# A change to a kernel

A Trainium2 kernel in Tile. Each change is traced through the code before it is run; then its result is given, and at the end why.

## The inputs

From the reference program:

~~~python
D_MODEL = 1024
BATCH = 1
SEQ = 256
DEPTH = 2
PLE_DIM = 256
D_FF = 2816
D_RNN = D_MODEL
RNN_BLOCKS = 16
RNN_BW = D_RNN // RNN_BLOCKS
CONV_W = 4
RG_C = 8.0
N_HEADS = 8
HEAD_DIM = 128
D_ATTN = N_HEADS * HEAD_DIM
Q_BLOCK = 128
N_IN = 2 * D_RNN + 3 * D_ATTN + N_HEADS + 2 * D_MODEL
EPS = 1e-6
GRID_W = 64
CTX_LEN = 256
CONV_WIDTH = 31
CONV_PAD = (CONV_WIDTH - 1) // 2
N_Q_HEADS = 16
N_KV_HEADS = 4
HEAD_DIM_2 = 64
WINDOW = 128
BLOCK = 128
ROPE_BASE = 10000.0
NORM_EPS = 1e-6
N_MOD = 9
N_CONV_LAYERS = (DEPTH + 1) // 2
N_ATTN_LAYERS = DEPTH // 2
Q_DIM = N_Q_HEADS * HEAD_DIM_2
KV_DIM = N_KV_HEADS * HEAD_DIM_2
_drawn_inputs = setup_inputs
def setup_inputs(seed=0):
    out = dict(first_inputs(seed))
    for name, value in second_inputs(seed + 1).items():
        if name != "x":
            out[name + "_2"] = value
    return out
def setup_inputs(seed=0):
    import zlib
    import numpy as np
    out = dict(_drawn_inputs(seed))
    spreads = {}
    factors = {'merge_b': 8.0,
     'rg_ba': 24.613,
     'rg_bx': 8.0,
     'q_norm': 5.802,
     'k_norm': 6.455,
     'ple_norm': 4.62,
     'ple_b_gate': 8.0,
     'conv_pw1_b_2': 8.0,
     'conv_dw_b_2': 5.441,
     'conv_ln_g_2': 2.688,
     'conv_ln_b_2': 7.131,
     'conv_pw2_b_2': 4.57,
     'attn_sink_2': 8.0}
    for name, (base, spread) in spreads.items():
        noise = np.random.default_rng([zlib.crc32(name.encode()), seed]).standard_normal(out[name].shape)
        drawn = base * np.exp(spread * noise) if base else spread * noise
        out[name] = __import__('jax').numpy.asarray(drawn.astype(out[name].dtype))
    for name, factor in factors.items():
        out[name] = (out[name] * factor).astype(out[name].dtype)
    return out
~~~

## The kernel

This version passes the check below. Parts that the changes do not touch are left out, as marked.

~~~python
import math
from contextlib import ExitStack, nullcontext
import numpy as np
import concourse.bass as bass
from concourse import mybir
from concourse._compat import with_exitstack
F32 = mybir.dt.float32
F32R = mybir.dt.float32r
BF16 = mybir.dt.bfloat16
AF = mybir.ActivationFunctionType
ALU = mybir.AluOpType
AX = mybir.AxisListType
PSUM = bass.MemoryType.PSUM
P = 128
D = 1024
KT = 8
S = 256
FF = 2816
FT = 22
EPS = 1e-6
NEG = -1.0e30
RG_C = 8.0
CONVW = 31
CPAD = 15
NPE = 12
BG_IN = 2.2
BG_OUT = 2.6
BG_PLE = 3.0
BG_X = 18.0
ADA_X = 0
ADA_J = 4
WARM = 14
BG_0 = 8.0
RPS = 2
ADA_F = 3
AHEAD = 8
LATE = (7, 8)
NT256 = 6
NT512 = 4
WB = 5
NBIG = 13
ULEN = S + 2 * CPAD
_VSPEC = []
for _l in range(2):
    _VSPEC += [
        (f"ffn1_norm{_l}", 8), (f"mix_norm{_l}", 8), (f"merge_b{_l}", 16), (f"conv_w{_l}", 32),
        (f"conv_b{_l}", 8), (f"rg_ba{_l}", 8), (f"rg_bx{_l}", 8), (f"q_norm{_l}", 1),
        (f"k_norm{_l}", 1), (f"f_b{_l}", 1), (f"ffn2_norm{_l}", 8), (f"ple_norm{_l}", 8),
        (f"ple_b{_l}", 8),
    ]
_VSPEC += [("lam", 16), ("final_norm", 8), ("final_g", 8), ("c", 8), ("c_ctx", 8)]
_VSPEC += [(f"norm_g{_l}", 24) for _l in range(2)]
_VSPEC += [("pw1_b", 16), ("dw_w", 248), ("dw_b", 8), ("ln_g", 8), ("ln_b", 8), ("pw2_b", 8), ("sink", 16)]
_VSPEC += [(f"ada_b{_l}", 72) for _l in range(2)]
VOFF = {}
NV = 0
for _n, _w in _VSPEC:
    VOFF[_n] = (NV, _w)
    NV += _w
NVS = VOFF["ada_b0"][0]
_CSPEC = [("ident", 128), ("tri", 128), ("triT", 128), ("sel", 32), ("oneh", 8), ("rot", 128), ("cos", 256), ("sin", 256)]
COFF = {}
NC_ = 0
for _n, _w in _CSPEC:
    COFF[_n] = (NC_, _w)
    NC_ += _w
def _constants():
    c = np.zeros((P, NC_), np.float32)
    def put(n, a):
        o, w = COFF[n]
        c[: a.shape[0], o : o + w] = a
    i = np.arange(P)
    put("ident", np.eye(P, dtype=np.float32))
    put("tri", np.where(i[None, :] <= i[:, None], 0.0, NEG).astype(np.float32))
    put("triT", np.where(i[:, None] <= i[None, :], 0.0, NEG).astype(np.float32))
    d = i % 64
    half = (d // 16) % 2
    partner = np.where(half == 0, i + 16, i - 16)
    rot = np.zeros((P, P), np.float32)
    rot[partner, i] = 1.0
# ... lines 81 to 86 left out
    put("cos", np.cos(ang).astype(np.float32))
    put("sin", (np.sin(ang) * np.where(half == 0, -1.0, 1.0)[:, None]).astype(np.float32))
    put("sel", np.tile(np.eye(32, dtype=np.float32), (4, 1)))
    oh = np.zeros((40, 8), np.float32)
# ... lines 91 to 94 left out
def _lay_ffin(w):
    return w.reshape(KT, P, 2, FT, P).transpose(3, 1, 2, 0, 4).reshape(FT, P, 2 * KT * P)
def _lay_ffout(w):
    return w.reshape(FT, P, KT, P).transpose(2, 1, 0, 3).reshape(KT, P, FT * P)
def _lay_cols(w, width):
    n = w.shape[1] // width
    return w.reshape(KT, P, n, width).transpose(2, 1, 0, 3).reshape(n, P, KT * width)
def _lay_ws(w):
    n = w.shape[1] // (2 * P)
    return w.reshape(KT, P, n, 2, P).transpose(2, 1, 3, 0, 4).reshape(n, P, 2 * KT * P)
def _col(v):
    return v.reshape(-1, P).T
def layout(inputs):
# ... lines 108 to 113 left out
    def put(n, x):
        o, w = VOFF[n]
        vec[: x.shape[0], o : o + w] = x
# ... lines 117 to 172 left out
    wq = w[:, :1024].reshape(1024, 16, 64)[:, heads].reshape(1024, 1024)
    out["aq"] = _lay_ws(wq)
    out["ak"] = _lay_ws(w[:, 1024:1280])
    out["av"] = _lay_cols(w[:, 1280:1536], 256)
    wo = a["attn_w_o_2"][0].reshape(16, 64, 1024)[heads].reshape(1024, 1024)
    out["ao"] = _lay_ws(wo)
    return {k: np.ascontiguousarray(v) for k, v in out.items()}
@with_exitstack
def tile_body(ctx, tc, I, out, stop=None, dbg=None):
    nc = tc.nc
    V, A, G, T = nc.vector, nc.scalar, nc.gpsimd, nc.tensor
    cp = ctx.enter_context(tc.tile_pool(name="cp", bufs=1))
    wp = ctx.enter_context(tc.tile_pool(name="wp", bufs=WB))
    big = ctx.enter_context(tc.tile_pool(name="big", bufs=NBIG))
    tp = ctx.enter_context(tc.tile_pool(name="tp", bufs=2))
    sp = ctx.enter_context(tc.tile_pool(name="sp", bufs=8))
    pm = ctx.enter_context(tc.tile_pool(name="pm", bufs=4, space=PSUM))
    pst = ctx.enter_context(tc.tile_pool(name="pst", bufs=3, space=PSUM))
    pad = ctx.enter_context(tc.tile_pool(name="pad", bufs=1, space=PSUM))
    uid = [0]
    def nm(s):
        uid[0] += 1
        return f"{s}_{uid[0]}"
    X = cp.tile([P, KT, 2 * S], F32, tag="X", name="X")
    vec = cp.tile([P, NVS], F32, tag="vec", name="vec")
    ones = cp.tile([P, P], F32, tag="ones", name="ones")
    V.memset(ones, 1.0)
    nc.sync.dma_start(vec[:, 0:8], I["vec"][:, 0:8])
    raw0 = wp.tile([P, 2048], F32, tag="wraw", name="wraw0", bufs=2)
    for h in range(2):
        for k in range(4 * h, 4 * h + 4, 2):
            nc.sync.dma_start(X[:, k : k + 2, 0:S], I["x0"][:, k : k + 2, :])
        nc.sync.dma_start(raw0[:, h * 1024 : (h + 1) * 1024], I["fi_a0"][0, :, h * 1024 : (h + 1) * 1024])
    def vc(n, j=0, w=1):
        return vec[:, VOFF[n][0] + j : VOFF[n][0] + j + w]
    mhalf = cp.tile([P, 8], F32, tag="mhalf", name="mhalf")
    V.memset(mhalf, -0.5)
    ident = cp.tile([P, P], F32, tag="ident", name="ident")
    sel = cp.tile([P, 32], F32, tag="sel", name="sel")
    identb = cp.tile([P, P], BF16, tag="identb", name="identb")
    tri = cp.tile([P, P], BF16, tag="trib", name="trib")
    triT = cp.tile([P, P], BF16, tag="triTb", name="triTb")
    oneh = cp.tile([40, 8], F32R, tag="onehr", name="onehr")
    def constants():
        nc.sync.dma_start(vec[:, 8:], I["vec"][:, 8:NVS])
        t = bigt([P, NC_])
        nc.sync.dma_start(t, I["cst"])
        c = lambda n: t[:, COFF[n][0] : COFF[n][0] + COFF[n][1]]
        V.tensor_copy(ident, c("ident"))
        V.tensor_copy(sel, c("sel"))
        V.tensor_copy(identb, c("ident"))
        V.tensor_copy(tri, c("tri"))
        V.tensor_copy(triT, c("triT"))
        V.tensor_copy(oneh, c("oneh")[:40])
    newest = [None, None]
    class Chunk:
        def __init__(self, src, E=2048, raw=None):
            if raw is None:
                raw = wp.tile([P, 2048], F32, tag="wraw", name=nm("wraw"), bufs=2)
                newest[0] = nc.sync.dma_start(raw[:, :E], src).ins
            self.p = []
            for o in range(0, E, 1024):
                e = min(1024, E - o)
                hi = wp.tile([P, 1024], F32R, tag="whi", name=nm("whi"))
                lo = wp.tile([P, 1024], F32R, tag="wlo", name=nm("wlo"))
                A.copy(hi[:, :e], raw[:, o : o + e])
                V.tensor_sub(lo[:, :e], raw[:, o : o + e], hi[:, :e])
                self.p.append((hi, lo))
        def __call__(self, t, w=P):
            hi, lo = self.p[t * w // 1024]
            o = t * w % 1024
            return hi[:, o : o + w], lo[:, o : o + w]
    load = Chunk
    def mm3(o, wh, wl, xh, xl, start, stop):
        T.matmul(o, wh, xh, start=start, stop=False)
        T.matmul(o, wh, xl, start=False, stop=False)
        newest[1] = T.matmul(o, wl, xh, start=False, stop=stop).ins
        return newest[1]
    def after(ins):
        return tc.issue_after(ins) if ins is not None else nullcontext()
    def ps(tag="mm"):
        pool = {"mm": pm, "st": pst, "ad": pad}[tag]
        return pool.tile([P, 512], F32, tag=tag, name=nm("ps" + tag))
    def tmp(w=S, tag=None, dt=F32, bufs=None):
        if tag is None:
            return tp.tile([P, w], dt, tag=f"t{w}", name=nm("tmp"), bufs=NT256 if w == S else NT512)
        return tp.tile([P, w], dt, tag=tag, name=nm("tmp"), bufs=bufs)
    def sm(w=2):
        return sp.tile([P, 8], F32, tag="sm", name=nm("sm"))[:, :w]
    def bigt(shape, dt=F32):
        n = 1
        for s_ in shape[1:]:
            n *= s_
        t = big.tile([P, 2048], dt, tag="big", name=nm("big"))[:, :n]
        if len(shape) == 3:
            t = t.rearrange("p (a b) -> p a b", a=shape[1])
        elif len(shape) == 4:
            t = t.rearrange("p (a b c) -> p a b c", a=shape[1], b=shape[2])
        return t
    class Sq:
        def __init__(self):
            self.n, self.last = 0, []
        def add(self, src):
            if self.n == 0:
                self.acc = tmp(S, "acc", bufs=4)
                G.tensor_tensor(out=self.acc, in0=src, in1=src, op=ALU.mult)
            elif self.n >= KT - 2:
                self.last.append(tmp())
                A.activation(self.last[-1], src, AF.Square)
            else:
                q = tmp()
                G.tensor_tensor(out=q, in0=src, in1=src, op=ALU.mult)
                G.tensor_tensor(out=self.acc, in0=self.acc, in1=q, op=ALU.add)
            self.n += 1
    def rs_cols(sq, inv, eps):
        p_ = ps("st")
        for i, q in enumerate([sq.acc] + sq.last):
            for m in range(2):
                T.matmul(p_[:, m : m + 1], q[:, m * P : (m + 1) * P], ones[:, 0:1], start=i == 0 and m == 0, stop=i == 2 and m == 1)
        return rs_psum(p_, inv, eps)
    def rs_psum(p_, inv, eps):
        v = sm()
        V.tensor_scalar(v, p_[:, 0:2], inv, eps, ALU.mult, ALU.add)
        r = sm()
        G.tensor_tensor(out=r, in0=v, in1=mhalf[:, 0:2], op=ALU.pow)
        return r
    def bcast(r):
        p_ = ps("st")
        for m in range(2):
            T.matmul(p_[:, m * P : (m + 1) * P], r[:, m : m + 1].to_broadcast([P, P]), ident, start=True, stop=True)
        R = tmp(S, "R")
        A.copy(R, p_[:, 0:S])
        return p_[:, 0:S], R
    def stt(o, a, s, b, op0, op1):
        V.scalar_tensor_tensor(o, a, s, b, op0, op1)
    def split(hi, lo, src):
        A.copy(hi, src)
        V.tensor_sub(lo, src, hi)
    class Pre:
        def __init__(self, gain):
            self.gain = gain
            self.h = None
        def add(self, n):
            if self.h is None:
                self.h = bigt([P, KT, S], F32R)
                self.l = bigt([P, KT, S], F32R)
                self.sq = Sq()
            x = X[:, n, 0:S]
            g = vc(self.gain, n)
            A.activation(self.h[:, n, :], x, AF.Copy, scale=g)
            stt(self.l[:, n, :], x, g, self.h[:, n, :], ALU.mult, ALU.subtract)
            self.sq.add(x)
        def done(self):
            self.r = rs_cols(self.sq, 1.0 / D, EPS)
            self.R = bcast(self.r)[1]
            self.Rb = self.R[:, None, :].to_broadcast([P, 2, S])
    def v2(ap):
        return ap.rearrange("p (a b) -> p a b", a=2)
    def gemm_pair(W, hh, hl):
        b = ps()
        ks = [(j, k) for j in range(2) for k in range(KT - 1)] + [(j, KT - 1) for j in range(2)]
        for j, k in ks:
            mm3(b[:, j * S : (j + 1) * S], *W(j * KT + k), hh[:, k, :], hl[:, k, :], j == 0 and k == 0, j == 1 and k == KT - 1)
        return b
    def ffn1st(pre, fi, fo, after, hook, first=None):
# ... lines 338 to 340 left out
        for f in range(FT):
            b = gemm_pair(first if first and f == 0 else load(I[fi][f]), pre.h, pre.l)
            t = tmp(512)
            V.tensor_tensor(out=v2(t), in0=v2(b), in1=pre.Rb, op=ALU.mult)
# ... lines 345 to 350 left out
        for n in range(KT):
            b = ps()
            for r in range(2):
                W = load(I[fo][n, :, r * 11 * P : (r + 1) * 11 * P], 11 * P)
# ... lines 355 to 358 left out
            stt(x, b[:, 0:S], 0.5, x, ALU.mult, ALU.add)
            after.add(n)
            hook("out", n)
    def softplus_table():
        c2 = cp.tile([P, 16], F32, tag="c2", name="c2")
# ... lines 364 to 367 left out
        A.activation(t, ab, AF.Tanh, scale=1.0 / 32)
# ... lines 369 to 371 left out
        V.tensor_tensor(out=e, in0=e, in1=d, op=ALU.mult)
# ... lines 373 to 376 left out
        V.tensor_tensor(out=e, in0=e, in1=d, op=ALU.mult)
        atanh2(c2, e, t, d)
        V.tensor_scalar(d, lam, -1.0, 0.0, ALU.mult, ALU.max)
        V.tensor_tensor(out=c2, in0=c2, in1=d, op=ALU.add)
        V.tensor_scalar(c2, c2, 2.0, None, ALU.mult)
        m2 = cp.tile([P, 16], F32, tag="m2", name="m2")
        V.tensor_scalar(m2, c2, -2.0, None, ALU.mult)
        return c2, m2
    def atanh2(o, w, z, h):
        V.tensor_tensor(out=z, in0=w, in1=w, op=ALU.mult)
        V.tensor_scalar(h, z, 2.0 / 15, None, ALU.mult)
        for c in (13, 11, 9, 7, 5, 3):
            stt(h, h, 2.0 / c, z, ALU.add, ALU.mult)
        stt(o, h, 2.0, w, ALU.add, ALU.mult)
    def mix(l, pre, after):
        pre.done()
        hh, hl, R, Rb, r = pre.h, pre.l, pre.R, pre.Rb, pre.r
        iv = sm()
        V.tensor_tensor(out=iv, in0=r, in1=r, op=ALU.mult)
        V.reciprocal(iv, iv)
        em = sp.tile([P, 2], F32, tag="em", name=nm("em"), bufs=1)
        V.tensor_scalar(em, iv, EPS, None, ALU.mult)
        rk = sp.tile([P, 2], F32, tag="rk", name=nm("rk"), bufs=1)
# ... lines 400 to 404 left out
        split(fh, fl, fr)
        pf = ps("st")
        for k in range(KT):
            mm3(pf[:8, 0:S], fh[:, k * 8 : k * 8 + 8], fl[:, k * 8 : k * 8 + 8], hh[:, k, :], hl[:, k, :], k == 0, k == KT - 1)
        f1, f2, f3, f4 = [tmp()[:8] for i in range(4)]
        V.tensor_tensor(out=f1, in0=pf[:8, 0:S], in1=R[:8], op=ALU.mult)
        V.tensor_scalar(f1, f1, vec[:8, VOFF[f"f_b{l}"][0] : VOFF[f"f_b{l}"][0] + 1], None, ALU.add)
        stt(f2, f1, -1.0, f1, ALU.mult, ALU.max)
        A.activation(f2, f2, AF.Tanh, scale=0.5)
# ... lines 414 to 416 left out
        V.tensor_tensor(out=f2, in0=f2, in1=f3, op=ALU.mult)
        atanh2(f2, f2, f3, f4)
        V.tensor_scalar(f1, f1, 0.0, None, ALU.min)
        V.tensor_tensor(out=f2, in0=f2, in1=f1, op=ALU.subtract)
        V.tensor_tensor_scan(f1, ones[:8, 0:1].to_broadcast([8, S]), f2, 0.0, ALU.mult, ALU.add)
        dc = tp.tile([40, S], F32R, tag="dc", name=nm("dc"), bufs=1)
        V.tensor_scalar(dc, ones[:40, 0:1].to_broadcast([40, S]), 0.0, None, ALU.mult)
        A.copy(dc[0:8], f1)
        V.tensor_tensor(out=f3, in0=f1, in1=dc[0:8], op=ALU.subtract)
        A.copy(dc[32:40], f3)
        rgw = bigt([P, 2048])
# ... lines 428 to 431 left out
        at = bigt([P, KT, S])
        hb_a = sp.tile([P, 8], F32, tag="hba", name=nm("hba"), bufs=1)
        hb_x = sp.tile([P, 8], F32, tag="hbx", name=nm("hbx"), bufs=1)
        hmb = sp.tile([P, 16], F32, tag="hmb", name=nm("hmb"), bufs=1)
# ... lines 436 to 438 left out
        def lru_front(n):
            y, t_ = xb[:, n, :], th[:, n, :]
            V.tensor_scalar(y, rx[:, n, :], vc(f"conv_w{l}", n * 4 + 3), vc(f"conv_b{l}", n), ALU.mult, ALU.add)
            for j in range(1, 4):
                stt(y[:, j:], rx[:, n, 0 : S - j], vc(f"conv_w{l}", n * 4 + 3 - j), y[:, j:], ALU.mult, ALU.add)
            b = ps("st")
            for j in range(2):
                T.matmul(b[:, j * S : (j + 1) * S], rgw[:, (j * KT + n) * P : (j * KT + n + 1) * P], y, start=True, stop=True)
            ta, ti, d = tmp(), tmp(), tmp()
            A.activation(ta, b[:, 0:S], AF.Tanh, bias=hb_a[:, n : n + 1], scale=0.5)
            A.activation(ti, b[:, S:512], AF.Tanh, bias=hb_x[:, n : n + 1], scale=0.5)
            c, m = c2[:, l * 8 + n : l * 8 + n + 1], m2[:, l * 8 + n : l * 8 + n + 1]
            A.activation(t_, ta, AF.Tanh, bias=c, scale=c)
            A.activation(d, ta, AF.Exp, bias=m, scale=m)
            A.activation(d, d, AF.Copy, scale=0.5, bias=0.5)
            stt(ta, t_, 1.0, d, ALU.add, ALU.mult)
# ... lines 455 to 458 left out
        def lru_back(n):
            u, t_ = xb[:, n, :], th[:, n, :]
            stt(u, u, -1.0, t_, ALU.mult, ALU.mult)
            V.tensor_tensor_scan(t_, at[:, n, :], u, 0.0, ALU.mult, ALU.add)
        for c in range(4):
            b = gemm_pair(load(I[f"rx{l}"][c]), hh, hl)
            for j in range(2):
                V.tensor_tensor(out=rx[:, 2 * c + j, :], in0=b[:, j * S : (j + 1) * S], in1=R, op=ALU.mult)
        qT = bigt([P, KT, S])
        kT = bigt([P, KT, S])
        vt = bigt([P, 2, D])
        def gemm_tok(W):
            b = ps()
            for m in range(2):
                for k in range(KT):
                    hx, lx = hh[:, k, m * P : (m + 1) * P], hl[:, k, m * P : (m + 1) * P]
                    mm3(b[:, m * S : (m + 1) * S], hx, lx, *W(k, S), k == 0, k == KT - 1)
            return b
        def qk(c, dst, gain):
            b = gemm_tok(load(I[f"qkv{l}"][c]))
            ss = sm(4)
            for j in range(4):
                jk = tmp()[:, :P]
                A.activation(jk, b[:, j * P : (j + 1) * P], AF.Square, accum_out=ss[:, j : j + 1])
            v = sm(4)
            for m in range(2):
                V.tensor_scalar(v[:, 2 * m : 2 * m + 2], ss[:, 2 * m : 2 * m + 2], 1.0 / P, em[:, m : m + 1], ALU.mult, ALU.add)
            f = sm(4)
            G.tensor_tensor(out=f, in0=v, in1=mhalf[:, 0:4], op=ALU.pow)
            y = tmp(512)
            for j in range(4):
                V.tensor_scalar(y[:, j * P : (j + 1) * P], b[:, j * P : (j + 1) * P], f[:, j : j + 1], None, ALU.mult)
            pt = ps("st")
            for j in range(4):
                m, hd = j // 2, j % 2
                T.transpose(pt[:, hd * S + m * P : hd * S + (m + 1) * P], y[:, j * P : (j + 1) * P], ident)
            h0 = 2 * (c % 4)
            o = dst[:, h0 : h0 + 2, :].rearrange("p a b -> p (a b)")
            A.activation(o, pt, AF.Copy, scale=gain)
        qg = sp.tile([P, 1], F32, tag="qg", name=nm("qg"), bufs=1)
        V.tensor_scalar(qg, vc(f"q_norm{l}"), 1.0 / math.sqrt(128.0), None, ALU.mult)
        for c in range(8, 12):
            b = gemm_tok(load(I[f"qkv{l}"][c]))
            for m in range(2):
                A.activation(vt[:, m, (c - 8) * S : (c - 7) * S], b[:, m * S : (m + 1) * S], AF.Copy, scale=rk[:, m : m + 1])
            lru_front(c - 8)
        for c in range(4, 8):
            qk(c, kT, vc(f"k_norm{l}"))
            lru_front(c)
        for c in range(4):
# ... lines 509 to 516 left out
            s = ps("st")
# ... lines 518 to 535 left out
            pt = ps("st")
# ... lines 537 to 547 left out
        def rgate(c):
            b = gemm_pair(load(I[f"rgate{l}"][c]), hh, hl)
            t = tmp(512)
            V.tensor_tensor(out=v2(t), in0=v2(b), in1=Rb, op=ALU.mult)
            A.activation(t, t, AF.Gelu_apprx_tanh)
            g = ya[:, 2 * c : 2 * c + 2, :].rearrange("p a b -> p (a b)")
            V.tensor_tensor(out=g, in0=g, in1=t, op=ALU.mult)
            split(yh[:, 2 * c : 2 * c + 2, :].rearrange("p a b -> p (a b)"), yl[:, 2 * c : 2 * c + 2, :].rearrange("p a b -> p (a b)"), g)
        tg = [bigt([P, KT, S]), bigt([P, KT, S])]
        def mgate(i, c):
            b = gemm_pair(load(I[("ga", "gb")[i] + str(l)][c]), hh, hl)
            t = tmp(512)
            V.tensor_tensor(out=v2(t), in0=v2(b), in1=Rb, op=ALU.mult)
            for j in range(2):
                n = 2 * c + j
                A.activation(tg[i][:, n, :], t[:, j * S : (j + 1) * S], AF.Tanh, bias=hmb[:, i * 8 + n : i * 8 + n + 1], scale=0.5)
# ... lines 564 to 578 left out
        for c in range(4):
            b = gemm_pair(load(I[f"wrnn{l}"][c]), yh, yl)
            g0 = tg[0][:, 2 * c : 2 * c + 2, :].rearrange("p a b -> p (a b)")
            g1 = tg[1][:, 2 * c : 2 * c + 2, :].rearrange("p a b -> p (a b)")
# ... lines 583 to 585 left out
        for c in range(4):
            b = gemm_pair(load(I[f"wo{l}"][c]), mh, ml)
            for j in range(2):
                x = X[:, 2 * c + j, 0:S]
                stt(x, b[:, j * S : (j + 1) * S], 0.5, x, ALU.mult, ALU.add)
                after.add(2 * c + j)
    def ple(l, pre, after, hook):
        pre.done()
# ... lines 594 to 598 left out
        hb = sp.tile([P, 8], F32, tag="hba", name=nm("hba"), bufs=1)
        V.tensor_scalar(hb, vc(f"ple_b{l}", 0, 8), 0.5, None, ALU.mult)
        W = load(I[f"pp{l}"])
# ... lines 602 to 608 left out
        for c in range(4):
            b = gemm_pair(load(I[f"pg{l}"][c]), pre.h, pre.l)
            t = tmp(512)
            V.tensor_tensor(out=v2(t), in0=v2(b), in1=pre.Rb, op=ALU.mult)
            for j in range(2):
# ... lines 614 to 618 left out
                stt(x, tj, 0.5, x, ALU.mult, ALU.add)
                after.add(n)
            hook("ple", c)
    mods = cp.tile([P, 2, 72, 2], F32, tag="mods", name="mods")
    cs = cp.tile([P, KT, 48], F32, tag="cs", name="cs")
    def ada(l, g):
        p_ = ps("ad")
        for b in range(9):
            for h in range(2):
                raw = bigt([P, 2048])
                with after(newest[0]):
                    nc.sync.dma_start(raw, I[f"ada{l}"][9 * g + b, h])
                yield
                with after(newest[1]):
                    for q in range(4):
                        T.matmul(p_[32 * q : 32 * q + 32, :], cs[:, 4 * h + q, 16 - 2 * b : 48 - 2 * b], raw[:, q * 512 : (q + 1) * 512], start=b == 0 and h == 0, stop=b == 8 and h == 1, tile_position=(0, 32 * q))
# ... lines 635 to 638 left out
        nc.sync.dma_start(bias, I["vec"][:, o : o + 36])
        q = ps("st")
        for j in range(4):
            T.matmul(q[:, 32 * j : 32 * j + 32], row[:, j * P : (j + 1) * P], sel, start=True, stop=True)
            m = mods[:, l, 36 * g : 36 * g + 36, :].rearrange("p (b j) s -> p j b s", j=4)[:, j]
            ab = bias.rearrange("p (b j) -> p j b", j=4)[:, j, :, None].to_broadcast([P, 9, 2])
# ... lines 645 to 647 left out
    def filler(n, keep=0):
        while n and len(todo) > keep:
            n -= 1
            if next(todo[0], 1):
                todo.pop(0)
                n += 1
    class Closing:
        def __init__(self):
            self.sq, self.gq = Sq(), Sq()
        def add(self, n):
            x = X[:, n, 0:S]
            self.sq.add(x)
            g = vc("final_norm", n)
            if n == 0:
                self.ga = tmp(S, "acc", bufs=4)
                A.activation(self.ga, x, AF.Square, scale=g)
            else:
                q = tmp()
                A.activation(q, x, AF.Square, scale=g)
                V.tensor_tensor(out=self.ga, in0=self.ga, in1=q, op=ALU.add)
        def cols(self):
            r1 = rs_cols(self.sq, 1.0 / D, EPS)
            p_ = ps("st")
            for m in range(2):
                T.matmul(p_[:, m : m + 1], self.ga[:, m * P : (m + 1) * P], ones[:, 0:1], start=True, stop=True)
            v, r12 = sm(), sm()
            V.tensor_tensor(out=v, in0=r1, in1=r1, op=ALU.mult)
            stt(v, p_[:, 0:2], 1.0 / D, v, ALU.mult, ALU.mult)
            V.tensor_scalar(v, v, EPS, None, ALU.add)
            G.tensor_tensor(out=r12, in0=v, in1=mhalf[:, 0:2], op=ALU.pow)
            V.tensor_tensor(out=r12, in0=r12, in1=r1, op=ALU.mult)
            return r1, r12
    def col(s):
        return slice(s * S, (s + 1) * S)
    def prepare(l):
        for i in range(3):
            sc = mods[:, l, 24 * i + 8 : 24 * i + 16, :]
            stt(sc, sc, 1.0, vc(f"norm_g{l}", 8 * i, 8)[:, :, None].to_broadcast([P, 8, 2]), ALU.add, ALU.mult)
            if i != 1:
                gt = mods[:, l, 24 * i + 16 : 24 * i + 24, :]
                V.tensor_scalar(gt, gt, 0.5, None, ALU.mult)
    def mod(l, i, what, n, s):
        j = 24 * i + 8 * what + n
        return mods[:, l, j, s : s + 1]
    class Act:
        def __init__(self, nt=KT, streams=(0, 1)):
            w = S * len(streams)
            self.o, self.per = streams[0] * S, 2048 // w
            self.hs, self.ls = [[bigt([P, self.per, w], F32R) for _ in range(-(-nt // self.per))] for _ in range(2)]
        def h(self, n, c):
            return self.hs[n // self.per][:, n % self.per, c.start - self.o : c.stop - self.o]
        def l(self, n, c):
            return self.ls[n // self.per][:, n % self.per, c.start - self.o : c.stop - self.o]
    def modnorm(l, i, s, r, H, gain=None):
        Rs = bcast(r)
        for n in range(KT):
            t = tmp()
            g = mod(l, i, 1, n, s) if gain is None else gain[:, n : n + 1]
            stt(t, X[:, n, col(s)], g, Rs[n >= RPS], ALU.mult, ALU.mult)
            A.activation(H.h(n, col(s)), t, AF.Identity, bias=mod(l, i, 0, n, s))
            stt(H.l(n, col(s)), t, mod(l, i, 0, n, s), H.h(n, col(s)), ALU.add, ALU.subtract)
    class After:
        def __init__(self):
            self.sq = [Sq(), Sq()]
        def add(self, n, s):
            self.sq[s].add(X[:, n, col(s)])
        def r(self, s):
            return rs_cols(self.sq[s], 1.0 / D, EPS)
    BOTH = slice(0, 2 * S)
    def pair_s(Ws, H, s, tag="mm"):
        bs = [ps(tag) for _ in Ws]
        js = [(i, j) for i in range(len(Ws)) for j in range(2)]
        order = [(k, q) for k in range(KT) for q in js] if len(Ws) > 1 else [(k, q) for q in js for k in range(KT)]
        for k, (i, j) in order:
            mm3(bs[i][:, j * S : (j + 1) * S], *Ws[i](j * KT + k), H.h(k, col(s)), H.l(k, col(s)), k == 0 and j == 0, k == KT - 1 and j == 1)
        return bs
    def pair_j(W, H):
        bs = [ps(), ps()]
        for j, b in enumerate(bs):
            for k in range(KT):
                mm3(b, *W(j * KT + k), H.h(k, BOTH), H.l(k, BOTH), k == 0, k == KT - 1)
        return bs
    def no_hook(*_):
        pass
    class Feed:
        def __init__(self, l, i, fi, fo):
            self.l, self.i, self.fi, self.fo = l, i, I[fi], I[fo]
        def ins(self, a, f0, f1, H, streams, hook=no_hook, f=None):
            both = len(streams) == 2
            f = f0 if f is None else f
            def use(f, c, g, u):
                t = tmp(512)[:, : c.stop - c.start] if both else tmp()
                A.activation(t, g, AF.Silu)
                V.tensor_tensor(out=t, in0=t, in1=u, op=ALU.mult)
                split(a.h(f - f0, c), a.l(f - f0, c), t)
            while f < f1:
                m = 2 if f == 0 and f1 > 1 else 1
                if m == 2 or not both:
                    Ws = [load(self.fi[f + q]) for q in range(m)]
                    for s in streams[::-1]:
                        for q, b in enumerate(pair_s(Ws, H, s)):
                            use(f + q, col(s), b[:, 0:S], b[:, S:512])
                else:
                    use(f, BOTH, *pair_j(load(self.fi[f]), H))
                f += m
                hook("in", f)
        def outs(self, a, f0, f1, streams, after=None, hook=no_hook, tail=None):
            both = len(streams) == 2
            nf = f1 - f0
            cuts = [(0, nf)] if nf <= 16 else [(0, 11), (11, nf)]
            n = 0
            while n < KT:
                m = 2 if n == 6 and after and both else 1
                Ws = [[load(self.fo[n + e, :, (f0 + p) * P : (f0 + q) * P], (q - p) * P) for p, q in cuts] for e in range(m)]
                for c in [BOTH] if both and m == 1 else [col(s) for s in streams[::-1]]:
                    for e in range(m):
                        b = ps()
                        for j in range(nf):
                            W, o = (Ws[e][0], 0) if j < cuts[0][1] else (Ws[e][1], cuts[1][0])
                            mm3(b[:, 0 : c.stop - c.start], *W(j - o), a.h(j, c), a.l(j, c), j == 0, j == nf - 1)
                        for s in streams[::-1]:
                            if c.start <= s * S < c.stop:
                                x = X[:, n + e, col(s)]
                                stt(x, b[:, s * S - c.start : s * S - c.start + S], mod(self.l, self.i, 2, n + e, s), x, ALU.mult, ALU.add)
                                if after:
                                    after.add(n + e, s)
                    if m == 2 and tail and c.start:
                        tail()
                n += m
                hook("out", n)
        def run(self, H, after, streams, hook=no_hook, tail=None):
            cut = (0, 11, FT) if len(streams) == 2 else (0, FT)
            for f0, f1 in zip(cut, cut[1:]):
                a = Act(f1 - f0, streams)
                self.ins(a, f0, f1, H, streams, hook)
                self.outs(a, f0, f1, streams, after if f1 == FT else None, hook, tail)
    class Conformer:
        def __init__(self, l, s, npe):
            self.l, self.s, self.npe = l, s, npe
            self.C = bigt([P, KT, S])
        def front(self, H):
            s, npe = self.s, self.npe
            self.acc = tmp(S, "acc", bufs=4)
            U = {}
            Uhl = bigt([P, 3, 2, ULEN], F32R) if npe else None
            self.marks = marks = {}
            def head(n):
                with after(marks.get(n - 2)):
                    b = pair_s([load(I["pw1"][n])], H, s)[0]
                t = tmp()
                A.activation(t, b[:, S:512], AF.Sigmoid, bias=vc("pw1_b", 8 + n))
                u = U[n] = tp.tile([P, ULEN], F32, tag="U", name=nm("U"), bufs=2)
# ... lines 800 to 806 left out
                whl = sp.tile([P, 2, npe], F32, tag="whl", name=nm("whl"), bufs=2)
                dw = vc("dw_w", n * CONVW, npe)
                A.copy(whl[:, 0].bitcast(F32R), dw)
                V.tensor_tensor(out=whl[:, 1], in0=dw, in1=whl[:, 0], op=ALU.subtract)
                pc = ps("st")
                for j in range(npe):
                    dg = tp.tile([P, 2, P], F32R, tag="t256", name=nm("dg"), bufs=NT256)
                    A.activation(dg[:, 0, :], ident, AF.Copy, scale=whl[:, 0, j : j + 1])
                    G.tensor_scalar(dg[:, 1, :], ident, whl[:, 1, j : j + 1], None, ALU.mult)
                    marks[n] = mm3(pc[:, 0:S], dg[:, 0, :], dg[:, 1, :], Us[:, 0, j : j + S], Us[:, 1, j : j + S], j == 0, j == npe - 1)
                A.activation(self.C[:, n, :], pc[:, 0:S], AF.Identity, bias=vc("dw_b", n))
# ... lines 818 to 834 left out
        def norm(self):
            s, C = self.s, self.C
            p_ = ps("st")
            T.matmul(p_[:, 0:S], ones, self.acc, start=True, stop=False)
            self.marks[KT] = T.matmul(p_[:, 0:S], ones, C[:, KT - 1, :], start=False, stop=True).ins
            mu = tmp()
            A.activation(mu, p_[:, 0:S], AF.Copy, scale=1.0 / D)
            pv = ps("st")
            for n in range(KT):
                c = C[:, n, :]
                V.tensor_tensor(out=c, in0=c, in1=mu, op=ALU.subtract)
                q = tmp()
                A.activation(q, c, AF.Square)
                for m in range(2):
                    T.matmul(pv[:, m : m + 1], q[:, m * P : (m + 1) * P], ones[:, 0:1], start=n == 0 and m == 0, stop=n == KT - 1 and m == 1)
            R = bcast(rs_psum(pv, 1.0 / D, EPS))[1]
            self.Z = Act(KT, (s,))
            for n in range(KT):
                c = C[:, n, :]
                stt(c, c, vc("ln_g", n), R, ALU.mult, ALU.mult)
                A.activation(c, c, AF.Silu, bias=vc("ln_b", n))
                split(self.Z.h(n, col(s)), self.Z.l(n, col(s)), c)
        def back(self, after, parts=((0, 1), (2,), (3,))):
            l, s = self.l, self.s
            for cs_ in parts:
                for c, b in zip(cs_, pair_s([load(I["pw2"][c]) for c in cs_], self.Z, s)):
                    for j in range(2):
                        n = 2 * c + j
                        t = tmp()
                        A.activation(t, b[:, j * S : (j + 1) * S], AF.Identity, scale=mod(l, 1, 2, n, s), bias=bg2[:, n, s : s + 1])
                        x = X[:, n, col(s)]
                        V.tensor_tensor(out=x, in0=x, in1=t, op=ALU.add)
                        after.add(n, s)
    def attend(l, H, after):
        xs = col(0)
        aux = big.tile([P, 2048], F32, tag="big", name=nm("big"))
        nc.sync.dma_start(aux[:, 0:640], I["cst"][:, COFF["rot"][0] :])
        rot, cos, sin = aux[:, 0:P], aux[:, P : P + S], aux[:, P + S : 640]
        kT = aux[:, 640:1664].rearrange("p (a b) -> p a b", a=2)
        half = (slice(0, 64), slice(64, P))
        vt = bigt([P, 4, 256])
        Wv, Wk = load(I["av"][0]), load(I["ak"][0])
        def keys_values(h):
            b = ps()
            for m in range(2):
                tb = slice((2 * h + m) * P, (2 * h + m + 1) * P)
                for k in range(KT):
                    mm3(b[:, m * S : (m + 1) * S], H.h(k, tb), H.l(k, tb), *Wv(k, S), k == 0, k == KT - 1)
            A.copy(vt[:, 2 * h : 2 * h + 2, :].rearrange("p a b -> p (a b)"), b)
            return pair_s([Wk], H, h)[0]
        b = keys_values(1)
        for t in range(2):
            A.copy(kT[:, t, P : 3 * P], b[:, t * S : (t + 1) * S])
        def rope(dst, src, scale):
            t, u = tmp(512), tmp(512)
            A.activation(t, src, AF.Copy, scale=scale)
            pr = ps("st")
            T.matmul(pr, rot, t, start=True, stop=True)
            G.tensor_tensor(out=v2(t), in0=v2(t), in1=cos[:, None, :].to_broadcast([P, 2, S]), op=ALU.mult)
            V.tensor_tensor(out=v2(u), in0=v2(pr), in1=sin[:, None, :].to_broadcast([P, 2, S]), op=ALU.mult)
            r = lambda x: x.rearrange("p (a b c) -> p a b c", a=2, b=2)
            V.tensor_tensor(out=dst, in0=r(t), in1=r(u), op=ALU.add)
        rope(kT.rearrange("p a (b c) -> p a b c", c=P)[:, :, ::3, :], keys_values(0), 1.0)
        kh = bigt([P, 2, 2, 512], F32R)
        kl = bigt([P, 2, 512], F32R)
        for t in range(2):
            for f in range(2):
                for to in (f, 1 - f):
                    A.copy(kh[half[to], t, f, :], kT[half[f], t])
                V.tensor_tensor(out=kl[half[f], t], in0=kT[half[f], t], in1=kh[half[f], t, f, :], op=ALU.subtract)
        qs = [bigt([P, KT, S], F32R) for _ in range(2)]
        o = Act(KT, (0,))
        heads = [h for t in range(8) for h in (8 * (t // 4) + t % 4, 8 * (t // 4) + 4 + t % 4)]
        def queries(c):
            b = pair_s([load(I["aq"][c])], H, 0, "st" if c == 3 else "mm")[0]
            q = tmp(512)
            rope(q.rearrange("p (a b c) -> p a b c", a=2, b=2), b, 0.125)
            q = v2(q)
            for f in range(2):
                n = slice(2 * c, 2 * c + 2)
                A.copy(qs[f][half[f], n, :], q[half[f]])
                V.tensor_tensor(out=qs[f][half[1 - f], n, :], in0=q[half[f]], in1=qs[f][half[f], n, :], op=ALU.subtract)
        def scores(h):
            t, f = h // 2, h % 2
            sink = vc("sink", heads[h])
            mx, su, es, ng = sm(), sm(), sm(), sm()
            ss, pr = [], []
            for qb in range(2):
                m = slice(3 * P, 4 * P) if qb == 0 else slice(0, P)
                qc = slice(qb * P, (qb + 1) * P)
                b = ps("mm")
                T.matmul(b, qs[f][:, t, qc], kh[:, t // 4, f, :], start=True, stop=False)
                T.matmul(b[:, m], identb, tri if qb == 0 else triT, start=False, stop=False)
                T.matmul(b, qs[f][half[f], t, qc], kl[half[f], t // 4, :], start=False, stop=True)
                V.tensor_reduce(mx[:, qb : qb + 1], b, AX.X, ALU.max)
                ss.append(b)
            V.tensor_scalar(ng, mx, sink, -1.0, ALU.max, ALU.mult)
            yield
            for qb in range(2):
                pr.append(tmp(512))
                A.activation(pr[qb], ss[qb], AF.Exp, bias=ng[:, qb : qb + 1], accum_out=su[:, qb : qb + 1])
            A.activation(es, ng, AF.Exp, bias=sink)
            yield
            V.tensor_tensor(out=su, in0=su, in1=es, op=ALU.add)
            V.reciprocal(su, su)
            for qb in range(2):
                V.tensor_scalar(pr[qb], pr[qb], su[:, qb : qb + 1], None, ALU.mult)
            yield pr
        def turn(pr, pp):
            for hk in range(2):
                pt = ps("st")
                for kb in range(2):
                    for qb in range(2):
                        T.transpose(pt[:, kb * S + qb * P : kb * S + (qb + 1) * P], pr[qb][:, (2 * hk + kb) * P : (2 * hk + kb + 1) * P], ident)
                A.copy(pp[:, hk, :], pt)
        def values(t, pair):
            ob = ps("ad")
            for kb in range(4):
                for f in range(2):
                    kv = 2 * (t // 4) + f
                    T.matmul(ob[half[f], 0:S], vt[:, (0, 2, 3, 1)[kb], kv * 64 : kv * 64 + 64], pair[f][:, kb // 2, (kb % 2) * S : (kb % 2 + 1) * S], start=kb == 0, stop=kb == 3, tile_position=(0, 64 * f))
            split(o.h(t, xs), o.l(t, xs), ob[:, xs])
        queries(0)
        queries(1)
        queries(2)
        N = 2 * KT
        g = {h: scores(h) for h in range(N)}
        for h in range(2):
            next(g[h])
        queries(3)
        next(g[0])
        next(g[1])
        pr = next(g[0])
        for h in range(N):
            if h + 2 < N:
                next(g[h + 2])
            nx = next(g[h + 1]) if h + 1 < N else None
            if h % 2 == 0:
                pp = bigt([P, 2, 2, 512])
            turn(pr, pp[:, h % 2])
            if h + 2 < N:
                next(g[h + 2])
            if h % 2:
                values(h // 2, [pp[:, 0], pp[:, 1]])
            pr = nx
        for c in range(4):
            b = pair_s([load(I["ao"][c])], o, 0)[0]
            for j in range(2):
                n = 2 * c + j
                x = X[:, n, xs]
                stt(x, b[:, j * S : (j + 1) * S], mod(l, 1, 2, n, 0), x, ALU.mult, ALU.add)
                after.add(n, 0)
    def dump(s=0):
        for n in range(KT):
            nc.sync.dma_start(out[:, n, :], X[:, n, col(s)])
    warm = pst.tile([P, 512], F32, tag="st", name="warm")
    A.activation(sm(1), ones[:, 0:1], AF.Silu)
    for _ in range(WARM):
        T.matmul(warm[:, 0:P], ones, ones, start=True, stop=True)
    pre = Pre("ffn1_norm0")
    for n in range(KT):
        pre.add(n)
    first = Chunk(None, raw=raw0)
    constants()
    V.memset(cs, 0.0)
    for j, n in enumerate(("c", "c_ctx")):
        A.activation(cs[:, :, 16 + j], vc(n, 0, 8), AF.Silu)
    c2, m2 = softplus_table()
    class Background:
        def __init__(self):
            self.q, self.credit = [], 0.0
        def run(self, us):
            self.credit += us
            while self.q and self.credit > 0:
                c = next(self.q[0], None)
                if c is None:
                    self.q.pop(0)
                else:
                    self.credit -= c
            if not self.q:
                self.credit = 0.0
    back = Background()
    SLACK = {"in": BG_IN, "out": BG_OUT, "ple": BG_PLE}
    def hook_ada(kind, i):
        if i % 3 < 2 if kind == "in" else i % 2:
            filler(1, keep=2)
    def hook_b0(kind, i):
        hook_ada(kind, i)
        if (kind, i) == ("in", 3):
            nc.sync.dma_start(X[:, :, S : 2 * S], I["ctx0"])
        if (kind, i) == ("in", 7):
            c = After()
            for n in range(KT):
                c.add(n, 1)
            V.tensor_copy(rctx, c.r(1))
    def hook_bg(kind, i):
        back.run(SLACK[kind])
    def hook_x(kind, i):
        back.run(SLACK[kind])
        if kind == "out" and i > KT - ADA_X:
            filler(1)
    def ctx_norm(cv):
        cv.norm()
        yield 10.0
    rctx = sp.tile([P, 2], F32, tag="rctx", name="rctx", bufs=1)
    bg2 = cp.tile([P, 8, 2], F32, tag="bg2", name="bg2")
    for l in range(2):
        p1 = Pre(f"mix_norm{l}")
        ffn1st(pre, f"fi_a{l}", f"fo_a{l}", p1, hook_bg if l else hook_ada, None if l else first)
        if stop == f"ffn1_{l}":
            return dump()
# ... lines 1046 to 1049 left out
        p3 = Pre(f"ple_norm{l}")
        ffn1st(p2, f"fi_b{l}", f"fo_b{l}", p3, hook_bg if l else hook_b0)
        if stop == f"ffn2_{l}":
            return dump()
        pre = Closing() if l else Pre("ffn1_norm1")
        if l == 0:
            filler(99, keep=2)
            prepare(0)
            V.tensor_tensor(out=bg2, in0=mods[:, 0, 40:48, :], in1=vc("pw2_b", 0, 8)[:, :, None].to_broadcast([P, 8, 2]), op=ALU.mult)
            H = Act(KT, (1,))
# ... lines 1060 to 1063 left out
        if l == 0:
# ... lines 1065 to 1068 left out
            H = Act(KT, (1,))
# ... lines 1070 to 1072 left out
    H = Act(KT, (0,))
    r1, r12 = pre.cols()
    gg = sp.tile([P, 8], F32, tag="gg", name="gg", bufs=1)
    V.tensor_tensor(out=gg, in0=vc("final_norm", 0, 8), in1=mods[:, 0, 8:16, 0], op=ALU.mult)
    modnorm(0, 0, 0, r12, H, gain=gg)
    R = bcast(r1)[1]
# ... lines 1079 to 1090 left out
    H = Act(KT, (0,))
# ... lines 1092 to 1102 left out
    for f in range(AHEAD):
# ... lines 1104 to 1110 left out
        elif late == 0:
            back.run(1e9)
            cx.norm()
        with after(cx.marks[LATE[late]] if late >= 0 else None):
            ff.ins(a, 0, f + 1, Hc, (1,), f=f)
    filler(left)
    cx.back(nxt)
    if stop in ("b2mid_0", "b2midc_0"):
        return dump("c" in stop)
    H = Act()
    modnorm(0, 2, 0, nxt.r(0), H)
    modnorm(0, 2, 1, rctx, H)
    nxt = After()
    ff.ins(a, 0, AHEAD, H, (0,))
    hook = lambda *_: filler(1)
    ff.outs(a, 0, AHEAD, (0, 1), None, hook)
    a = Act(FT - AHEAD)
    ff.ins(a, AHEAD, FT, H, (0, 1), hook)
    filler(99)
    prepare(1)
    H = Act()
# ... lines 1132 to 1135 left out
    cur = After()
    H2 = []
    def tail():
        H2.append(Act())
        modnorm(1, 1, 1, cur.r(1), H2[0])
    Feed(1, 0, "fi_c1", "fo_c1").run(H, cur, (0, 1), tail=tail)
    if stop in ("b2ffn1_1", "b2ffn1c_1"):
        return dump("c" in stop)
    H = H2[0]
    modnorm(1, 1, 0, cur.r(0), H)
    nxt = After()
    attend(1, H, nxt)
    if stop == "b2mid_1":
        return dump()
    H = Act(KT, (0,))
    modnorm(1, 2, 0, nxt.r(0), H)
    nxt = After()
    Feed(1, 2, "fi_d1", "fo_d1").run(H, nxt, (0,))
    R = bcast(nxt.r(0))[0]
    for n in range(KT):
        x = X[:, n, col(0)]
        stt(x, x, vc("final_g", n), R, ALU.mult, ALU.mult)
        if n % 2:
            nc.sync.dma_start(out[:, n - 1 : n + 1, :], X[:, n - 1 : n + 1, col(0)])
_OUT = (P, KT, S)
def kernel(**inputs):
    import concourse.bacc as _bacc
    import concourse.tile as _tile
    from concourse.bass_utils import run_bass_kernel_spmd as _run
    arrays = layout(inputs)
    nc = _bacc.Bacc("TRN2", target_bir_lowering=False, num_devices=1)
    I = {n: nc.dram_tensor(n, a.shape, mybir.dt.from_np(a.dtype), kind="ExternalInput").ap() for n, a in arrays.items()}
    out = nc.dram_tensor("out", _OUT, F32, kind="ExternalOutput").ap()
    with _tile.TileContext(nc, schedule_with_timeline_sim=True) as tc:
        tile_body(tc, I, out)
    r = _run(nc, [arrays], core_ids=[0])
    o = r.results[0]["out"]
    return np.ascontiguousarray(o.transpose(2, 1, 0).reshape(1, S, D))
~~~

## The check

Each version is built for the chip and then run in the instruction-level simulator with its race detector on. The run must end, and the outputs must be finite and agree with the reference within bounds. A version can fail by a data race, a semaphore race, a deadlock, NaN or inf, wrong values, a read of memory that it has not written, or a refusal by the build. The simulator fills memory that was never written with NaN and refuses most reads of bytes that still belong to an earlier tile. Tile gives a tile its slot at its first write; tiles of one tag take their slots in the order in which the code first writes them, while other ready work may be reordered; a deadlock over slots is found when the kernel is built.

## Change 1, to the kernel above

~~~diff
--- before.py
+++ after.py
@@ -211,8 +211,10 @@
     sel = cp.tile([P, 32], F32, tag="sel", name="sel")
     identb = cp.tile([P, P], BF16, tag="identb", name="identb")
     tri = cp.tile([P, P], BF16, tag="trib", name="trib")
-    triT = cp.tile([P, P], BF16, tag="triTb", name="triTb")
     oneh = cp.tile([40, 8], F32R, tag="onehr", name="onehr")
+    identr = cp.tile([P, P], F32R, tag="identr", name="identr")
+    trir = cp.tile([P, P], F32R, tag="trir", name="trir")
+    triTr = cp.tile([P, P], F32R, tag="triTr", name="triTr")
     def constants():
         nc.sync.dma_start(vec[:, 8:], I["vec"][:, 8:NVS])
         t = bigt([P, NC_])
@@ -222,7 +224,9 @@
         V.tensor_copy(sel, c("sel"))
         V.tensor_copy(identb, c("ident"))
         V.tensor_copy(tri, c("tri"))
-        V.tensor_copy(triT, c("triT"))
+        V.tensor_copy(identr, c("ident"))
+        V.tensor_copy(trir, c("tri"))
+        V.tensor_copy(triTr, c("triT"))
         V.tensor_copy(oneh, c("oneh")[:40])
     newest = [None, None]
     class Chunk:
@@ -865,6 +869,7 @@
                         x = X[:, n, col(s)]
                         V.tensor_tensor(out=x, in0=x, in1=t, op=ALU.add)
                         after.add(n, s)
+    after_ = after
     def attend(l, H, after):
         xs = col(0)
         aux = big.tile([P, 2048], F32, tag="big", name=nm("big"))
@@ -872,6 +877,9 @@
         rot, cos, sin = aux[:, 0:P], aux[:, P : P + S], aux[:, P + S : 640]
         kT = aux[:, 640:1664].rearrange("p (a b) -> p a b", a=2)
         half = (slice(0, 64), slice(64, P))
+        kl = bigt([P, 2, 2, 512], F32R)
+        G.memset(kl.bitcast(F32), 0.0)
+        A.activation(sm(1), ones[:, 0:1], AF.Exp)
         vt = bigt([P, 4, 256])
         Wv, Wk = load(I["av"][0]), load(I["ak"][0])
         def keys_values(h):
@@ -896,17 +904,16 @@
             V.tensor_tensor(out=dst, in0=r(t), in1=r(u), op=ALU.add)
         rope(kT.rearrange("p a (b c) -> p a b c", c=P)[:, :, ::3, :], keys_values(0), 1.0)
         kh = bigt([P, 2, 2, 512], F32R)
-        kl = bigt([P, 2, 512], F32R)
         for t in range(2):
             for f in range(2):
                 for to in (f, 1 - f):
                     A.copy(kh[half[to], t, f, :], kT[half[f], t])
-                V.tensor_tensor(out=kl[half[f], t], in0=kT[half[f], t], in1=kh[half[f], t, f, :], op=ALU.subtract)
+                V.tensor_tensor(out=kl[half[f], t, f, :], in0=kT[half[f], t], in1=kh[half[f], t, f, :], op=ALU.subtract)
         qs = [bigt([P, KT, S], F32R) for _ in range(2)]
         o = Act(KT, (0,))
         heads = [h for t in range(8) for h in (8 * (t // 4) + t % 4, 8 * (t // 4) + 4 + t % 4)]
         def queries(c):
-            b = pair_s([load(I["aq"][c])], H, 0, "st" if c == 3 else "mm")[0]
+            b = pair_s([load(I["aq"][c])], H, 0)[0]
             q = tmp(512)
             rope(q.rearrange("p (a b c) -> p a b c", a=2, b=2), b, 0.125)
             q = v2(q)
@@ -914,6 +921,7 @@
                 n = slice(2 * c, 2 * c + 2)
                 A.copy(qs[f][half[f], n, :], q[half[f]])
                 V.tensor_tensor(out=qs[f][half[1 - f], n, :], in0=q[half[f]], in1=qs[f][half[f], n, :], op=ALU.subtract)
+        last = {}
         def scores(h):
             t, f = h // 2, h % 2
             sink = vc("sink", heads[h])
@@ -924,8 +932,8 @@
                 qc = slice(qb * P, (qb + 1) * P)
                 b = ps("mm")
                 T.matmul(b, qs[f][:, t, qc], kh[:, t // 4, f, :], start=True, stop=False)
-                T.matmul(b[:, m], identb, tri if qb == 0 else triT, start=False, stop=False)
-                T.matmul(b, qs[f][half[f], t, qc], kl[half[f], t // 4, :], start=False, stop=True)
+                T.matmul(b, qs[f][:, t, qc], kl[:, t // 4, f, :], start=False, stop=False)
+                T.matmul(b[:, m], identr, trir if qb == 0 else triTr, start=False, stop=True)
                 V.tensor_reduce(mx[:, qb : qb + 1], b, AX.X, ALU.max)
                 ss.append(b)
             V.tensor_scalar(ng, mx, sink, -1.0, ALU.max, ALU.mult)
@@ -938,7 +946,7 @@
             V.tensor_tensor(out=su, in0=su, in1=es, op=ALU.add)
             V.reciprocal(su, su)
             for qb in range(2):
-                V.tensor_scalar(pr[qb], pr[qb], su[:, qb : qb + 1], None, ALU.mult)
+                last[h] = V.tensor_scalar(pr[qb], pr[qb], su[:, qb : qb + 1], None, ALU.mult).ins
             yield pr
         def turn(pr, pp):
             for hk in range(2):
@@ -956,13 +964,12 @@
             split(o.h(t, xs), o.l(t, xs), ob[:, xs])
         queries(0)
         queries(1)
-        queries(2)
         N = 2 * KT
         g = {h: scores(h) for h in range(N)}
         for h in range(2):
             next(g[h])
-        queries(3)
         next(g[0])
+        queries(2)
         next(g[1])
         pr = next(g[0])
         for h in range(N):
@@ -971,6 +978,8 @@
             nx = next(g[h + 1]) if h + 1 < N else None
             if h % 2 == 0:
                 pp = bigt([P, 2, 2, 512])
+            if h == 3:
+                queries(3)
             turn(pr, pp[:, h % 2])
             if h + 2 < N:
                 next(g[h + 2])
@@ -978,7 +987,9 @@
                 values(h // 2, [pp[:, 0], pp[:, 1]])
             pr = nx
         for c in range(4):
-            b = pair_s([load(I["ao"][c])], o, 0)[0]
+            with after_(last[11 + c]):
+                W = load(I["ao"][c])
+            b = pair_s([W], o, 0)[0]
             for j in range(2):
                 n = 2 * c + j
                 x = X[:, n, xs]
@@ -1163,7 +1174,7 @@
     import concourse.tile as _tile
     from concourse.bass_utils import run_bass_kernel_spmd as _run
     arrays = layout(inputs)
-    nc = _bacc.Bacc("TRN2", target_bir_lowering=False, num_devices=1)
+    nc = _bacc.Bacc("TRN2", target_bir_lowering=False, num_devices=1, dynamic_dma_scratch_size=1024)
     I = {n: nc.dram_tensor(n, a.shape, mybir.dt.from_np(a.dtype), kind="ExternalInput").ap() for n, a in arrays.items()}
     out = nc.dram_tensor("out", _OUT, F32, kind="ExternalOutput").ap()
     with _tile.TileContext(nc, schedule_with_timeline_sim=True) as tc:
~~~

### Trace

1. The hunks, in order.
- `cp` pool: bf16 `triT` goes; F32R `identr`, `trir`, `triTr` [128,128] come in.
- `constants()`: three `V.tensor_copy` fill them from tile `t`.
- `after_ = after` names the ordering helper outside `attend`.
- `attend` head: `kl` becomes [128,2,2,512] F32R in tag `big`, zeroed by `G.memset(kl.bitcast(F32), 0.0)`; a dummy `Exp` into `sm(1)`.
- The key split writes `kl[half[f], t, f, :]`.
- `queries(3)` takes PSUM tag `mm` instead of `st`.
- `scores`: the lo matmul uses 128 rows and runs second; the mask matmul is F32R and carries `stop`; `last[h]` is recorded.
- `queries(2)` moves between `next(g[0])` and `next(g[1])`; `queries(3)` moves to `h == 3`.
- The `ao` loads are issued after `last[11 + c]`.
- DMA scratch is set to 1024.

2. Removed name. The printed uses of `triT` were the copy and the mask matmul, and both are replaced. Lines 509 to 547 of `mix` are left out; `tri` and `identb` remain for them.

3. SBUF space. Added 3 × 512 bytes, removed 256: growth of 1280 bytes per partition. The Trainium skill, page SBUF — State Buffer, puts the descriptor scratch at 16 KiB, so a setting of 1024 frees far more than that. Every printed DMA is `nc.sync.dma_start`, which does not go through GpSimd's descriptor rings.

4. `after_` and `last`. The parameter `after` of `attend` shadows the helper, and `after_` keeps it. Keys 11 to 14 are read. The third stage of `scores(h+1)` runs in trip h, so `last[0..15]` all exist before the `ao` loop. The edge joins the `V.tensor_sub` of `Chunk` to an earlier VectorE instruction. It points backwards in code order and closes no cycle.

5. Values of the scores. `qs[f]` holds q hi in `half[f]` and q lo in `half[1 - f]`. `kh[:, t, f]` holds k hi in both halves, so matmul one gives hi·hi + lo·hi. `kl[:, t, f]` holds k lo in `half[f]` and zero in the other half, so matmul two gives q hi·k lo + q lo·0, the same sum as before. The memset covers 2·2·512 = 2048 elements, the whole tile, so the zero halves are written before any read. The q lo rows are written in `queries`, so no NaN meets the zeros.

6. PSUM flags. Matmul one has `start=True` over all 512 columns of the bank; the other two add. The Trainium skill, page PSUM — Partial Sum Buffer, states that the last-matmul flag has no observable effect on hardware, so `stop=True` on the 128-column mask matmul changes nothing there. The identity times 0 or -1e30 stays finite, and `Exp` sends the masked columns to zero.

7. Are the queries written before they are read? `scores(h)` reads `qs[f][:, h // 2]`; `queries(c)` writes t = 2c and 2c+1. Heads 0 to 7 need t = 0..3, written by `queries(0)` and `queries(1)`. Head 8 (t = 4) first runs in trip 6, after `queries(2)`. Head 12 (t = 6) runs in trip 10, after `queries(3)` in trip 3. Every read has its writer ahead of it.

8. Tag `mm`, 4 slots, at `queries(2)`. The first stages of g0 and g1 take 4 slots. `next(g[0])` writes the two `Exp` that free g0's pair. `queries(2)` takes one of them and frees it at `A.activation(t, src, ...)` in `rope`. Trip 0 then gives g2 two slots. At trip 3 the first stage of g5 fills the four slots with g4 and g5, and the `Exp` of g4 were already written at the end of trip 2, so `queries(3)` gets a slot from g4 provided those `Exp` can run.

9. Tag `t512`, `NT512 = 4`. Users here: `pr.append(tmp(512))` twice per head, and three per `queries`: `q`, then `t`, `u` in `rope`. First writes come as t, u, q. The write of q, `V.tensor_tensor(out=dst, in0=r(t), in1=r(u), op=ALU.add)`, reads t and u, so all three are live together. In the passing code `queries(3)` ran before any `Exp`, with all 4 slots free.

10. At the new `queries(2)`. Code order of first writes: pr0[0], pr0[1], t, u, q, pr1[0], pr1[1]. The first four fill the tag, and q needs a fifth slot. t and u are freed only by q's own write, so a pr0 tile must go. pr0 is freed by `turn(pr, ...)` of trip 0, later in the code. Other ready work may be reordered, so the question is whether that `turn` can run ahead of q.

11. What `turn` of head 0 needs. The third stage of g0 on VectorE uses `su` and `es`, already allocated, and no new `t512` tile. `pp` needs a `big` slot: H 4, aux, kl, vt, kh, qs 2, o 2 and pp make 13, equal to `NBIG = 13`. The two `o` tiles are first written later, in `values`, and the passing code has the same count. `pt = ps("st")`: `pr = ps("st")` of the rope comes first and is freed when u is written. The transposes of pr0 can therefore run, pr0[0] and pr0[1] are freed, and q gets a slot. This point is passable by reordering.

12. At `queries(3)` in trip 3. Live in order: pr3 (two tiles, written end of trip 1), pr4 (two tiles, end of trip 2). Then t, u, q. All 4 slots are held by pr3 and pr4.
- t needs a slot: pr3 must be freed by `turn` of trip 3, which writes two `pt` tiles of tag `st`.
- In code order the rope's `pr = ps("st")` precedes those `pt` tiles, since `queries(3)` stands above `turn(pr, pp[:, h % 2])`.
- That tile is first written by `T.matmul(pr, rot, t, start=True, stop=True)`, which reads t.
- Tiles of one tag are first written in code order, so the `pt` tiles of trips 3 and 4 wait for that matmul, which waits for t, which waits for a slot that only those transposes free.

13. Does step 11 survive the same test? There t and u get slots 3 and 4, so the rope matmul runs and the `st` order is met. It holds. In trip 3 no free slot exists for t: pr4 is first written before t in code order, and its only release is the `turn` of trip 4, also behind the rope's `st` tile. No line breaks the cycle.

14. Remaining places. The dummy `Exp` reads `ones` and writes an unread `sm` tile. GpSimd writes SBUF only. Whether the build accepts an F32-view memset of a tile later read as F32R is not shown by the printed lines, and the Trainium skill does not say.

15. Weighing. The cycle t → `t512` slot → `turn` → `st` order → rope matmul → t holds on every schedule and should be found at build time as a deadlock over slots. An operand refusal over the memset is only possible and ranks below. Values, flags and read order are sound. The forecast is a deadlock.

Verdict before the run: it deadlocks (chance of passing: 5 in 100).

### Result

The version deadlocked.

~~~text
DeadlockException: Deadlock detected!
Tile wraw_4326_31121 (needed by I-31122, InstDMACopy from kernel.py::236) is waiting for a slot of tag 'wraw' of pool 'wp' (bufs=2); all of that tag's slots are held by wraw_4310_30988, wraw_4318_31054.
Tile tmp_4186_30488 (needed by I-30490, InstActivation from kernel.py::898) is waiting for a slot of tag 't512' of pool 'tp' (bufs=4); all of that tag's slots are held by tmp_4159_30356, tmp_4160_30358, tmp_4171_30404, tmp_4172_30406.
Tile psmm_4199_30537 (needed by I-30538, InstMatmult from kernel.py::934) is waiting for a slot of tag 'mm' of pool 'pm' (bufs=4); all of that tag's slots are held by psmm_4177_30413, psmm_4178_30418, psmm_4184_30438, psmm_4198_30532.
If the tiles on a line above must be live at the same time, raise bufs= for their tag or give some of them another tag.
  line 1180, in kernel: with _tile.TileContext(nc, schedule_with_timeline_sim=True) as tc:
~~~

## Trying a fix

Step 12 names this cycle: tmp_4186, the rope's t at line 898, waits while pr3 (tmp_4159, tmp_4160) and pr4 (tmp_4171, tmp_4172) fill t512's 4 slots. The early queries(3) set it off; turn of trip 3 must precede it. The psmm_4199 and wraw_4326 waits follow downstream.

~~~diff
--- before.py
+++ after.py
@@ -979,7 +979,7 @@
             if h % 2 == 0:
                 pp = bigt([P, 2, 2, 512])
+            turn(pr, pp[:, h % 2])
             if h == 3:
                 queries(3)
-            turn(pr, pp[:, h % 2])
             if h + 2 < N:
                 next(g[h + 2])
~~~

turn of trip 3 now precedes the rope in tag st and frees pr3, so t and u get its two slots. q is a fifth tile and needs pr4 released by turn of trip 4, whose pt tiles follow the satisfied rope tile; its pp waits at most for values of trip 3. queries(2) already passed by such reordering. Head 12 still comes later. No space is added. The F32-view memset of kl and the values remain untested risks. Chance of passing: 84 in 100.

The patched version passed the check.

The run confirms that the order fits four `t512` slots, with the memset line kept; the patched version was not run on a chip. The patch cures the fault for the check. It gives up issuing `queries(3)` before the transposes of trip 3. "must precede it" holds only for `queries(3)` in trip 3, with the tags as they are and while `NT512` stays 4. `queries(2)` has the same fifth tile and still relies on reordering: a place to watch, which the run does not require mending.

## Why change 1 failed

The check's own rule decides the case: tiles of one tag are first written in code order. Reordering cannot free a slot whose release stands behind such a write while that write itself waits for the slot.

The passing version was not run on a chip.

On a chip. The build stops while the instructions are being ordered, so no program exists and nothing reaches a chip.

The trace in hindsight. Steps 12 and 13 decided it and hold. One clause of step 1 is too strong: the `ao` edge itself holds back only VectorE's `V.tensor_sub`, as step 4 has it, not the first two weight DMAs; the third waits for a `wraw` slot that the held `V.tensor_sub` keep. By the count of names the two `wraw` holders in the message are `ao` loads, issued without waiting for `last[11]`. The memset doubt of step 14 is settled for the build and simulator only, since the patched version keeps that line. The same pass supports steps 5 to 7. Step 11, the escape at `queries(2)` with four slots, is borne out by the failing run: a stop there would leave q waiting, which VectorE writes, while the message has t waiting behind two heads' pr tiles, as in trip 3. The patched version leans on the same escape a second time, for q of `queries(3)`. The remark in step 11 that the passing code has the same count is too strong: there `queries(3)`, the last reader of H, stood before every `pp`, so H's four `big` slots could be free by then, while the change keeps H live into trip 3. The count of 13 still fits. Step 2 rested on left-out lines of `mix`. Step 3 covered only the printed DMAs and assumed the scratch setting is in bytes.

To carry over. When a call that allocates temporaries is moved into a pipelined loop, count the tiles of each tag live at the new place plus those the call needs together, against `bufs`. Then check whether the instructions that free the held slots must first write a tile of another tag that stands, in code order, behind one that the moved call cannot write until it has such a slot.
